# A change to a kernel

A Trainium2 kernel in Tile. Each change is traced through the code before it is run; then its result is given, and at the end why.

## The inputs

From the reference program:

~~~python
D_MODEL = 1024
BATCH = 1
SEQ = 2048
DEPTH = 1
CHUNK = 64
MIX_WIDTH = D_MODEL
RET_WIDTH = MIX_WIDTH // 2
RWKV_WIDTH = MIX_WIDTH - RET_WIDTH
RET_HEADS = 4
RET_HEAD_DIM = RET_WIDTH // RET_HEADS
RWKV_HEAD_DIM = 64
RWKV_HEADS = RWKV_WIDTH // RWKV_HEAD_DIM
DECAY_LORA = 64
AAA_LORA = 64
GATE_LORA = 128
RWKV_COLS = 3 * RWKV_WIDTH + DECAY_LORA + AAA_LORA + GATE_LORA
IN_COLS = 4 * RET_WIDTH + RWKV_COLS
N_GROUPS = 4
EXPERTS_PER_GROUP = 8
N_EXPERTS = N_GROUPS * EXPERTS_PER_GROUP
TOP_K = 2
D_EXPERT = 512
MOE_BLOCK = 128
ROPE_BASE = 10000.0
NORM_EPS = 1e-6
RET_GN_EPS = 1e-5
RWKV_GN_EPS = 64e-5
kernel_name = 'hymba_retnet_rwkv7_hiermoe_block'
_drawn_inputs = setup_inputs
def setup_inputs(seed: int = 0) -> dict:
    key = jax.random.key(seed)
    ks = jax.random.split(key, 24)
    L, D = DEPTH, D_MODEL
    nrm = lambda k, shape, s: jax.random.normal(k, shape, jnp.float32) * s
    return {
        'x': nrm(ks[0], (BATCH, SEQ, D), 1.0),
        'norm1_gain': 1.0 + nrm(ks[1], (L, D), 0.02),
        'w_in': nrm(ks[2], (L, D, IN_COLS), D ** -0.5),
        'ret_gn_gain': 1.0 + nrm(ks[3], (L, RET_WIDTH), 0.02),
        'rwkv_mu': jax.random.uniform(ks[4], (L, RWKV_COLS), jnp.float32),
        'rwkv_w0': nrm(ks[5], (L, RWKV_WIDTH), 0.5) + 0.5,
        'rwkv_w_up': nrm(ks[6], (L, DECAY_LORA, RWKV_WIDTH), 0.5 * DECAY_LORA ** -0.5),
        'rwkv_a0': nrm(ks[7], (L, RWKV_WIDTH), 0.5),
        'rwkv_a_up': nrm(ks[8], (L, AAA_LORA, RWKV_WIDTH), 0.5 * AAA_LORA ** -0.5),
        'rwkv_g_up': nrm(ks[9], (L, GATE_LORA, RWKV_WIDTH), GATE_LORA ** -0.5),
        'rwkv_k_k': 0.85 + nrm(ks[10], (L, RWKV_WIDTH), 0.05),
        'rwkv_k_a': 1.0 + nrm(ks[11], (L, RWKV_WIDTH), 0.05),
        'rwkv_r_k': nrm(ks[12], (L, RWKV_HEADS, RWKV_HEAD_DIM), 0.1),
        'rwkv_gn_gain': 1.0 + nrm(ks[13], (L, RWKV_WIDTH), 0.02),
        'w_out': nrm(ks[14], (L, MIX_WIDTH, D), MIX_WIDTH ** -0.5),
        'norm2_gain': 1.0 + nrm(ks[15], (L, D), 0.02),
        'w_route_group': nrm(ks[16], (L, D, N_GROUPS), D ** -0.5),
        'b_route_group': nrm(ks[17], (L, N_GROUPS), 0.01),
        'w_route_expert': nrm(ks[18], (L, D, N_EXPERTS), D ** -0.5),
        'b_route_expert': nrm(ks[19], (L, N_EXPERTS), 0.01),
        'w_gate': nrm(ks[20], (L, N_EXPERTS, D, D_EXPERT), D ** -0.5),
        'w_up': nrm(ks[21], (L, N_EXPERTS, D, D_EXPERT), D ** -0.5),
        'w_down': nrm(ks[22], (L, N_EXPERTS, D_EXPERT, D), D_EXPERT ** -0.5),
        'final_norm_gain': 1.0 + nrm(ks[23], (D,), 0.02),
    }
def setup_inputs(seed=0):
    import zlib
    import numpy as np
    out = dict(_drawn_inputs(seed))
    spreads = {}
    factors = {'ret_gn_gain': 13.111,
     'rwkv_k_k': 24.046,
     'rwkv_gn_gain': 14.589,
     'b_route_group': 24.42,
     'b_route_expert': 14.198,
     'final_norm_gain': 8.472,
     'norm2_gain': 4.261}
    for name, (base, spread) in spreads.items():
        noise = np.random.default_rng([zlib.crc32(name.encode()), seed]).standard_normal(out[name].shape)
        drawn = base * np.exp(spread * noise) if base else spread * noise
        out[name] = __import__('jax').numpy.asarray(drawn.astype(out[name].dtype))
    for name, factor in factors.items():
        out[name] = (out[name] * factor).astype(out[name].dtype)
    return out
~~~

## The kernel

This version passes the check below. Parts that the changes do not touch are left out, as marked.

~~~python
import math
from contextlib import ExitStack
import numpy as np
import concourse.bass as bass
import concourse.tile as tile
from concourse import mybir
F32 = mybir.dt.float32
F32R = mybir.dt.float32r
BF16 = mybir.dt.bfloat16
I32 = mybir.dt.int32
AF = mybir.ActivationFunctionType
ALU = mybir.AluOpType
AX = mybir.AxisListType
PSUM = bass.MemoryType.PSUM
DRAM = bass.MemoryType.DRAM
S = 2048
TS = 2176
D = 1024
G = 512
NG = S // G
SG = 256
C0 = math.exp(-0.5)
ADL, ADB, NXS = (0, 1), 0, 2
YB, TB, HB = (2, 1), 1, 13
PRI, PRW, PRF, PRC, PRO = 2000, 10000, 6000, 10000, 0
PB = (2,) * 6 + (1,) * 4
XPL = (1, 3, 5)
NAH = 0
NFS = 6
FB = (2, 2, 2, 2, 2, 2, 2, 1, 1)
NRAW, NSP = 7, ((4, 0, 0), (4, 0, 0), (4, 0, 0))
SPLITS = ("av ap av vp", "av ap av av", "av ap av vp")
PRP, PRQ, PRN, PRA, PRM, PRT = 2000, 7000, 8, 6, 0, 0
RSC = 128.0 ** -0.5
PC = {"mu": (0, 14), "w0": (14, 4), "a0": (18, 4), "k_k": (22, 4), "k_a": (26, 4), "r_k": (30, 4),
      "gn": (34, 4), "rgn": (38, 4)}
CC = {}
def _const_blob():
    p = np.arange(128)
    parts = []
    def add(name, a):
        a = np.asarray(a, np.float32).reshape(128, -1)
        off = sum(x.shape[1] for x in parts)
        CC[name] = (off, a.shape[1])
        parts.append(a)
    same = (p[:, None] // 64 == p[None, :] // 64).astype(np.float32)
    add("ident", np.eye(128))
# ... lines 48 to 58 left out
    for h in range(4):
        e = np.exp(lg[h] * np.abs(n - m))
        dm.append(np.where((m // 64) <= (n // 64), e, 0.0) * RSC)
    add("dmask", np.concatenate(dm, 1))
    add("qdec", np.stack([np.exp(lg[h] * (p + 1.0)) * RSC for h in range(4)], 1))
# ... lines 64 to 66 left out
def _xident():
    xi = np.zeros((4, 32, 8, 32), np.float32)
    for q in range(4):
        for r in range(8):
            xi[q, :, r, 4 * r + q] = 1.0
    return xi.reshape(128, 8, 32)
def _const_blob2():
    p = np.arange(128)
    off, parts = {}, []
    def add(name, a):
        a = np.asarray(a, np.float32)
        off[name] = (sum(x.shape[1] for x in parts), a.shape[1])
        parts.append(a)
    add("ident", np.eye(128))
    add("tris", (p[:, None] < p[None, :]))
# ... lines 82 to 89 left out
SPARE = np.tile((S + np.arange(TS) % 128).astype(np.float32).reshape(16, -1), (8, 1))
def _rope_tables():
    half = 64
    inv = np.float32(10000.0) ** (-(np.arange(half, dtype=np.float32)) / np.float32(half))
    inv = (10000.0 ** (-np.arange(half, dtype=np.float64) / half)).astype(np.float32)
    ang = (np.arange(S, dtype=np.float32)[None, :] * inv[:, None]).astype(np.float32)
    c, s = np.cos(ang.astype(np.float64)), np.sin(ang.astype(np.float64))
    return (np.concatenate([c, c], 0).astype(np.float32), np.concatenate([s, -s], 0).astype(np.float32))
def build(tc, A, out, dbg=None, phases=3):
    nc = tc.nc
    V, SC, GP, PE, SY = nc.vector, nc.scalar, nc.gpsimd, nc.tensor, nc.sync
    es = ExitStack()
    dram = es.enter_context(tc.tile_pool(name="dram", bufs=1, space=DRAM))
    pf_d = dram.tile([14, 128, S], F32, name="pf_d")
    mx_d = dram.tile([8, 128, S], F32, name="mx_d")
    h_d = dram.tile([S + 128, D], F32, name="h_d")
    xt_d = dram.tile([S, D], F32, name="xt_d")
    tab_d = dram.tile([32 * TS, 1], F32, name="tab_d")
    tw_d = dram.tile([32 * TS, 1], F32, name="tw_d")
    nl_d = dram.tile([16, 32, 32, 32], F32, name="nl_d")
    xl_d = dram.tile([16, 32, 32, 32], F32, name="xl_d")
    def mk(lab):
        if dbg is not None:
            dbg.setdefault("marks", []).append((lab, int(nc.get_next_instruction_name()[2:])))
    def mm(o, l, r, start=True, stop=True):
        PE.matmul(o, l, r, start=start, stop=stop)
    def rsqrt(pool, v, n, tag):
        y = pool.tile([128, n], F32, name=f"rs_y{n}", tag=f"rsy{n}")
        t = pool.tile([128, n], F32, name=f"rs_t{n}", tag=f"rst{n}")
        hx = pool.tile([128, n], F32, name=f"rs_h{n}", tag=f"rsh{n}")
        V.tensor_scalar(y.bitcast(I32), v.bitcast(I32), 1, None, op0=ALU.arith_shift_right)
        V.tensor_scalar(y.bitcast(I32), y.bitcast(I32), -1.0, float(0x5F3759DF), op0=ALU.mult, op1=ALU.add)
        V.tensor_scalar(hx, v, -0.5, None, op0=ALU.mult)
        for _ in range(3):
            V.tensor_tensor(t, y, y, op=ALU.mult)
            V.tensor_tensor(t, t, hx, op=ALU.mult)
            V.scalar_tensor_tensor(y, t, 1.5, y, op0=ALU.add, op1=ALU.mult)
        return y
    def split_w(hl, raw):
        SC.copy(hl[:, 0], raw)
        V.tensor_tensor(hl[:, 1], raw, hl[:, 0].bitcast(F32), op=ALU.subtract)
    def split_ps(ps, dst_h, dst_l):
        SC.copy(dst_h, ps)
        V.tensor_tensor(dst_l, ps, dst_h.bitcast(F32), op=ALU.subtract)
    rw, ga = ExitStack(), ExitStack()
    def opener(stack, side):
        return lambda n, b, **kw: stack.enter_context(tc.tile_pool(name=n, bufs=b, side=side, reuse_waits="tile", **kw))
    lp, gp = opener(rw, "left"), opener(ga, "right")
    tr, rp, sm, cp = lp("tr", 8), lp("rp", 1), lp("sm", 2), lp("cp", 1)
    pb, pr, py, pz = lp("pb", 2, space=PSUM), lp("pr", 1, space=PSUM), lp("py", 1, space=PSUM), lp("pz", 1, space=PSUM)
# ... lines 140 to 142 left out
    if True:
        cst = cp.tile([128, CST.shape[1]], F32, name="cst")
        SY.dma_start(cst, A["cst"])
        csg = gc.tile([128, CSG.shape[1]], F32, name="csg")
        SY.dma_start(csg, A["csg"])
        def cc(n, t=cst):
            o, w = CC[n]
            return t[:, o:o + w]
        ident, blk2, sel2, maskp = cc("ident"), cc("blk2"), cc("sel2"), cc("maskp")
        scanm, dmask, qdec, kdec = cc("scanm"), cc("dmask", csg), cc("qdec", csg), cc("kdec", csg)
        pcol = cp.tile([128, 42], F32, name="pcol")
        SY.dma_start(pcol, A["pcol"])
        def pcl(n, i):
            o, _ = PC[n]
            return pcol[:, o + i:o + i + 1]
        def pcr(n):
            o, w = PC[n]
            return pcol[:, o:o + w]
        pd = cp.tile([128, 14 + 4 * 4], F32, name="pd")
# ... lines 162 to 167 left out
        hrg = cp.tile([128, 4], F32, name="hrg")
        V.tensor_scalar(hrg, pcr("rgn"), 0.5, None, op0=ALU.mult)
        hrk = cp.tile([128, 4], F32, name="hrk")
        V.tensor_scalar(hrk, pcr("r_k"), 0.5, None, op0=ALU.mult)
        lw = cp.tile([128, 2, 512], F32, name="lw")
# ... lines 173 to 175 left out
        g1c = cp.tile([128, 8], F32, name="g1c")
        SY.dma_start(g1c, A["g1c"])
        prevc = cp.tile([128, 14], F32, name="prevc")
        V.memset(prevc, 0.0)
        epsn = cp.tile([128, 1], F32, name="epsn")
        V.memset(epsn, 1e-6)
        sbd = cp.tile([128, 4, 128], F32, name="sbd")
        V.memset(sbd, 0.0)
        srt = gc.tile([128, 4, 128], F32, name="srt")
        V.memset(srt, 0.0)
        inv_ = [cp.tile([128, 4, 2, 128], F32, name=f"inv{i}") for i in range(2)]
        for b_ in inv_:
            GP.memset(b_, 0.0)
        mbd = cp.tile([128, 4, 128], F32, name="mbd")
        GP.memset(mbd, 0.0)
        wbd = cp.tile([128, 4, 128], F32, name="wbd")
        GP.memset(wbd, 0.0)
        def soon():
            return tc.high_priority(offset=PRI)
        def wchunk(src):
            raw = wr.tile([128, 512], F32, name="wraw")
            SY.dma_start(raw, src)
            hl = wh.tile([128, 2, 512], F32R, name="whl")
            with soon():
                SC.copy(hl[:, 0], raw)
                V.tensor_tensor(hl[:, 1], raw, hl[:, 0].bitcast(F32), op=ALU.subtract)
            return hl
        def gemm_fm(i, nT):
            ps = pj.tile([128, 512], F32, name="pj")
            for kh in range(2):
                hl = wchunk(A["win"][i, :, kh * 512:(kh + 1) * 512])
                for k in range(4):
                    wa, wb = (hl[:, z, k * 128:(k + 1) * 128] for z in range(2))
                    n = nT[kh * 4 + k]
                    mm(ps, wa, n[:, 0], kh + k == 0, False)
                    mm(ps, wa, n[:, 1], False, False)
                    mm(ps, wb, n[:, 0], False, kh == 1 and k == 3)
            return ps
        def gemm_v(i, nT):
            ps = [pj.tile([128, 2, 256], F32, name="pj") for _ in range(2)]
            for kh in range(4):
                hl = wchunk(A["wv"][i, kh // 2, :, (kh % 2) * 512:(kh % 2 + 1) * 512])
                for q in range(2):
                    for z in range(2):
                        sl = slice((q * 2 + z) * 128, (q * 2 + z + 1) * 128)
                        for k in range(2):
                            wa, wb = (hl[:, y, k * 256:(k + 1) * 256] for y in range(2))
                            n = nT[kh * 2 + k]
                            mm(ps[q][:, z], n[:, 0, sl], wa, z + k + kh == 0, False)
# ... lines 225 to 227 left out
        XN = {}
        def norm_a(g):
            ss = sm.tile([128, 4, 2], F32, name="ss1")
            for tt in range(4):
                r0 = g * G + tt * 128
                if g == 0:
                    xr = ntp.tile([128, 2, 512], F32, name=f"nT{tt}")
                    SY.dma_start(xr.rearrange("p z c -> p (z c)"), A["x"][r0:r0 + 128, :])
                for hf in range(2):
                    if g == 0:
                        xt = xr[:, hf]
                    else:
                        xt = ev.tile([128, 512], F32, name="ev")
# ... lines 241 to 243 left out
            for k in range(8):
                xs.append(xp.tile([128, 512], F32, name=f"x{k}"))
                SY.dma_start(xs[k], A["xt"][k * 128:(k + 1) * 128, g * G:(g + 1) * G])
            v = sm.tile([128, 4], F32, name="v1")
# ... lines 248 to 250 left out
        def norm_b(g):
            (xs, rs), nT = XN.pop(g), []
            ps = pj.tile([128, 512], F32, name="pj")
            for tt in range(4):
                mm(ps[:, tt * 128:(tt + 1) * 128], rs[:, tt:tt + 1].to_broadcast([128, 128]), ident, tt == 0, tt == 3)
            rsb = ev.tile([128, 512], F32, name="ev")
            with soon():
                SC.copy(rsb, ps)
            for k in range(8):
                n = ntp.tile([128, 2, 512], F32R, name=f"nT{k}")
                with soon():
                    (GP if k in XPL else V).tensor_tensor(xs[k], xs[k], rsb, op=ALU.mult)
                    SC.activation(n[:, 0], xs[k], AF.Copy, scale=g1c[:, k:k + 1])
                    V.scalar_tensor_tensor(n[:, 1], xs[k], g1c[:, k:k + 1], n[:, 0].bitcast(F32),
                                           op0=ALU.mult, op1=ALU.subtract)
                nT.append(n)
            return nT
        def rwkv_proj(g, nT):
            for ti in (12, 13, 4, 5, 6, 7, 0, 1, 2, 3, 8, 9, 10, 11):
                ps = gemm_fm(12 + ti, nT)
                fo = ev.tile([128, 512], F32, name="ev")
# ... lines 272 to 279 left out
                elif ti == 13:
                    SC.activation(fo, fo, AF.Tanh, scale=0.5)
                    GP.tensor_scalar(fo, fo, 0.5, 0.5, op0=ALU.mult, op1=ALU.add)
                SY.dma_start(pf_d[ti, :, g * G:(g + 1) * G], fo)
        def head_center(y, nh, hd, eps, sq):
            y3 = y.rearrange("p (h d) -> p h d", h=nh)
            s1 = sm.tile([128, nh], F32, name=f"hs{nh}", tag=f"hs{nh}")
            V.tensor_reduce(s1, y3, axis=AX.X, op=ALU.add)
            V.tensor_scalar(s1, s1, -1.0 / hd, None, op0=ALU.mult)
            GP.tensor_tensor(y3, y3, s1[:, :, None].to_broadcast([128, nh, hd]), op=ALU.add)
            SC.activation(sq, y, AF.Square)
            v1 = sm.tile([128, nh], F32, name=f"hv{nh}", tag=f"hv{nh}")
            V.tensor_reduce(v1, sq.rearrange("p (h d) -> p h d", h=nh), axis=AX.X, op=ALU.add)
            V.tensor_scalar(v1, v1, 1.0 / hd, eps, op0=ALU.mult, op1=ALU.add)
            rs = rsqrt(sm, v1, nh, "hn")
            GP.tensor_tensor(y3, y3, rs[:, :, None].to_broadcast([128, nh, hd]), op=ALU.mult)
        ST, FN = {}, {}
        def rwkv_prep(u):
            t0 = u * 128
            mk(f'prep{u}')
            ar = rp.tile([128, 4, 2, 128], F32, name="ar", bufs=2)
            pt = rp.tile([128, 4, 2, 2, 128], F32, name="pt", bufs=2)
            bkt = rp.tile([128, 2, 512], F32, name="bkt", bufs=2)
            uv = rp.tile([128, 2, 512], F32, name="uv", bufs=2)
            bon = rp.tile([128, 4, 128], F32, name="bon", bufs=3)
            wc = rp.tile([128, 4, 2], F32, name="wc", bufs=2)
            def tmp(tag="tr", **kw):
                return tr.tile([128, 512], F32, name=tag, tag=tag, **kw)
            f3 = lambda x: x.rearrange("p (f t) -> p f t", f=4)
            c8 = lambda x: x.rearrange("p (c t) -> p c t", t=64)
            lo = tr.tile([128, 128], F32, name="lo", bufs=1)
            lg = tr.tile([128, 128], F32, name="lg", bufs=3)
# ... lines 312 to 316 left out
            psw = pb.tile([128, 4, 128], F32, name="pb")
            for i in range(4):
                mm(psw[:, i], lw[0:64, 0, i * 128:(i + 1) * 128], lo[0:64], i == 0, i == 3)
            psa = pb.tile([128, 4, 128], F32, name="pb")
# ... lines 321 to 334 left out
            pss = pb.tile([128, 8], F32, name="pb")
            for i in range(4):
                mm(pss, f3(kk2)[:, i], sel2[:, i * 8:(i + 1) * 8], i == 0, i == 3)
            inv8 = sm.tile([128, 8], F32, name="inv8")
# ... lines 339 to 341 left out
            psi = pb.tile([128, 4, 128], F32, name="pb")
# ... lines 343 to 350 left out
            bk = tr.tile([128, 8, 128], F32, name="bk", bufs=1)
# ... lines 352 to 364 left out
            psb = pb.tile([128, 4, 128], F32, name="pb")
            mm(psb.rearrange("p f t -> p (f t)"), blk2, rt)
            V.tensor_tensor(bon, psb, f3(vt), op=ALU.mult)
            psv = pb.tile([128, 512], F32, name="pb")
# ... lines 369 to 377 left out
            for i in range(0, 4, 2):
                for h in range(2):
                    hs = slice(h * 64, h * 64 + 64)
                    psp = pb.tile([128, 4, 128], F32, name="pb")
# ... lines 382 to 387 left out
                pst = pb.tile([128, 2, 2, 128], F32, name="pb")
# ... lines 389 to 397 left out
            ln = rp.tile([128, 32, 32], F32, name="ln")
            xl = rp.tile([128, 8, 32], F32, name="xl")
            tm = rp.tile([128, 80], F32, name="tm")
# ... lines 401 to 412 left out
        def rwkv_inv(u):
# ... lines 414 to 417 left out
            t1s = rp.tile([128, 4, 32], F32, name="t1s")
            t2s = rp.tile([128, 4, 32], F32, name="t2s")
# ... lines 420 to 427 left out
            ps = py.tile([128, 3, 4, 32], F32, name="psi")
# ... lines 429 to 440 left out
        def rwkv_chain(u):
# ... lines 442 to 444 left out
            for c in range(2):
                psr = pr.tile([128, 8, 64], F32, name="psr")
# ... lines 447 to 450 left out
                rs_ = rp.tile([128, 4, 64], F32, name="rs_")
# ... lines 452 to 454 left out
                if c == 0:
                    yt = tr.tile([128, 512], F32, name="yt", bufs=2)
                SC.copy(yt[c * 64:c * 64 + 64], psr[64:128].rearrange("p h v -> p (h v)"))
                psu = pz.tile([128, 4, 64], F32, name="psz")
# ... lines 459 to 463 left out
                pss_ = pz.tile([128, 4, 128], F32, name="psz")
# ... lines 465 to 470 left out
                psy = [q.tile([128, 4, 64], F32, name=n)[0:64] for q, n in ((pz, "psz"), (pr, "psr"))]
# ... lines 472 to 478 left out
        def rwkv_fin(u):
# ... lines 480 to 483 left out
            head_center(yt, 8, 64, 64e-5, py.tile([128, 512], F32, name="psi"))
            psn = py.tile([128, 4, 128], F32, name="psi")
# ... lines 486 to 490 left out
            psg = py.tile([128, 4, 128], F32, name="psi")
# ... lines 492 to 495 left out
        VT = {}
        def ret_head(g, h, nT, cs_t, sn_t):
            def rope(ps, nm):
                t1 = rk.tile([128, 512], F32, name=nm)
                t_2 = ev.tile([128, 512], F32, name="ev")
                with soon():
                    V.tensor_tensor(t1, ps, cs_t, op=ALU.mult)
                    V.tensor_tensor(t_2[0:64], ps[64:128], sn_t[64:128], op=ALU.mult)
                    V.tensor_tensor(t_2[64:128], ps[0:64], sn_t[0:64], op=ALU.mult)
                GP.tensor_tensor(t1, t1, t_2, op=ALU.add)
                return t1
            kT = rope(gemm_fm(4 + h, nT), "kT")
            qT = rope(gemm_fm(h, nT), "qT")
            gs = rk.tile([128, 512], F32, name="gs")
# ... lines 510 to 513 left out
            if h % 2 == 0:
                vtm = gc.tile([128, 4, 256], F32, name="vtm")
# ... lines 516 to 524 left out
        def core(g, h, kT, qT, gs, vtm):
# ... lines 526 to 528 left out
            pst = pk.tile([128, 4, 128], F32, name=pkn)
            for b in range(4):
                PE.transpose(pst[:, b], kT[:, b * 128:(b + 1) * 128], ident)
            ktm = rc.tile([128, 4, 128], F32, name="rc")
            SC.activation(ktm, pst, AF.Copy, scale=kdec[:, h:h + 1])
            pss = pk.tile([128, 4, 128], F32, name=pkn)
# ... lines 535 to 537 left out
            sT = rc.tile([128, 4, 128], F32, name="rc")
            V.tensor_tensor(sT, pss, dmask[:, None, h * 128:(h + 1) * 128].to_broadcast([128, 4, 128]), op=ALU.mult)
            psk = pk.tile([128, 4, 128], F32, name=pkn)
            for b in range(4):
                mm(psk[:, b], ktm[:, b], vtm[:, b, vs], b == 0, b == 3)
            sb = rc.tile([128, 4, 128], F32, name="rc")
# ... lines 544 to 547 left out
            psy = pk.tile([128, 512], F32, name=pkn)
# ... lines 549 to 551 left out
            y = rc.tile([128, 512], F32, name="rc")
            SC.activation(y, psy, AF.Copy, scale=qdec[:, h:h + 1])
            psy = pk.tile([128, 512], F32, name=pkn)
# ... lines 555 to 557 left out
            head_center(y, 4, 128, 1e-5, pk.tile([128, 512], F32, name=pkn))
            psn = pk.tile([128, 512], F32, name=pkn)
            for b in range(4):
                PE.transpose(psn[:, b * 128:(b + 1) * 128], y[:, b * 128:(b + 1) * 128], ident)
            mo = rc.tile([128, 512], F32, name="rc")
# ... lines 563 to 565 left out
        for g in range(NG):
# ... lines 567 to 590 left out
            cs_t = gc.tile([128, 512], F32, name="cs_t")
            sn_t = gc.tile([128, 512], F32, name="sn_t")
# ... lines 593 to 602 left out
    rwp, tpp, accl = lp("rwp", NRAW), lp("tpp", 2, space=PSUM), lp("accl", 3, space=PSUM)
    k2, s2, accr = kp("k2", 1), kp("s2", 2), kp("accr", 3, space=PSUM)
    mrp, wop7, wop, hxp, xhp, mtp = gp("mrp", 2), gp("wop7", 1), gp("wop", 1), gp("hxp", 3), gp("xhp", 2), gp("mtp", 2)
    if True:
        ct = k2.tile([128, CST2.shape[1]], F32, name="ct")
# ... lines 608 to 611 left out
        g2b = k2.tile([128, D], F32, name="g2b")
        SY.dma_start(g2b, A["g2"].broadcast_to([128, D]))
        wrt = k2.tile([128, 8, 36], F32, name="wrt")
        SY.dma_start(wrt, A["wr"])
        brt = k2.tile([128, 36], F32, name="brt")
        SY.dma_start(brt, A["br"].broadcast_to([128, 36]))
        wgt = k2.tile([128, 16, 2], F32, name="wgt")
        base = k2.tile([128, 32], F32, name="base")
        V.tensor_copy(base, eoff)
        g2c = k2.tile([128, 8], F32, name="g2c")
        SY.dma_start(g2c, A["g2c"])
        V.tensor_tensor(wrt, wrt, g2c[:, :, None].to_broadcast([128, 8, 36]), op=ALU.mult)
        fill = hxp.tile([128, 2, TS // 16], F32, name="w4")
        GP.memset(fill[:, 1], 0.0)
        SY.dma_start(fill[:, 0], A["spare"])
        for z, d in enumerate((tab_d, tw_d)):
# ... lines 628 to 630 left out
        wo = [(wop7 if k == 7 else wop).tile([128, 2, 1024], F32R, name=f"wo{k}") for k in range(8)]
        for k in range(7, -1, -1):
            for hf in range(2):
                raw = mrp.tile([128, 512], F32, name="mraw")
# ... lines 635 to 637 left out
        def w4(t):
            return rwp.tile([128, D], F32, name="raw") if t >= PRN else hxp.tile([128, D], F32, name="w4")
        def tile2(t):
            r0 = t * 128
            mT = []
            for z in range(1, -1, -1):
                raw = mrp.tile([128, 512], F32, name="mraw").rearrange("p (k t) -> p k t", k=4)
                SY.dma_start(raw, mx_d[z * 4:z * 4 + 4, :, r0:r0 + 128].rearrange("k p t -> p k t"))
                m = mtp.tile([128, 2, 4, 128], F32R, name="mT")
# ... lines 647 to 650 left out
            ps = [accr.tile([128, 512], F32, name="acc") for _ in range(2)]
# ... lines 652 to 663 left out
        def post(tiles):
            t0, n = tiles[0][0], len(tiles)
            ss = s2.tile([128, 2, 2], F32, name="ss")[:, 0:n]
            psl = tpp.tile([128, n, 36], F32, name="tp")
            for q, (t, hx) in enumerate(tiles):
                xT = []
                for hf in range(2):
                    ps = accl.tile([128, 4, 128], F32, name="acc") if t >= PRA else tpp.tile([128, 4, 128], F32, name="tp")
                    for k in range(4):
                        PE.transpose(ps[:, k], hx[:, (hf * 4 + k) * 128:(hf * 4 + k + 1) * 128], ident)
                    xT.append(xhp.tile([128, 4, 128], F32, name="xh"))
                    SC.copy(xT[hf], ps)
                for hf in range(2):
                    sq = xhp.tile([128, 512], BF16, name="sq", bufs=1)
                    SC.activation(sq, hx[:, hf * 512:(hf + 1) * 512], AF.Square, accum_out=ss[:, q, hf:hf + 1])
                SY.dma_start(h_d[t * 128:(t + 1) * 128, :], hx)
                for k in range(8):
                    mm(psl[:, q], xT[k // 4][:, k % 4], wrt[:, k], q + k == 0, q == n - 1 and k == 7)
            def sm_(nm, *shape, dt=F32, **kw):
                return s2.tile([128, 2, *shape], dt, name=nm, **kw)[:, 0:n]
            def over(x, m):
                return x[:, :, None].to_broadcast([128, n, m])
            def row(x, m):
                return x[:, None, :].to_broadcast([128, n, m])
# ... lines 688 to 694 left out
            def first(val, m_, iot, nm):
                m = sm_(nm + "m")
                V.tensor_reduce(m, val, axis=AX.X, op=ALU.max)
                eq = sm_(nm + "e", m_)
                V.tensor_tensor(eq, val, over(m, m_), op=ALU.is_equal)
                V.scalar_tensor_tensor(eq, eq, -64.0, row(iot, m_), op0=ALU.mult, op1=ALU.add)
                i = sm_(nm + "i")
                V.tensor_reduce(i, eq, axis=AX.X, op=ALU.min)
                V.tensor_tensor(eq, eq, over(i, m_), op=ALU.is_equal)
                return m, eq
# ... lines 705 to 717 left out
            oh = s2.tile([128, 2, 2, 32], F32, name="oh", bufs=1)[:, :, 0:n]
# ... lines 719 to 723 left out
            psc = tpp.tile([128, n + 1, 32], F32, name="tp")
            for q in range(n + 1):
                for i in range(min(q + 1, n)):
                    mm(psc[:, q], tris if i == q else ones, os_[:, i], q == 0, q == n and i == n - 1)
            ps_ = sm_("ps", 32, bufs=1)
            V.tensor_tensor(ps_, psc[:, 0:n], row(base, 32), op=ALU.add)
            V.tensor_tensor(base, base, psc[:, n], op=ALU.add)
            sl = s2.tile([128, 2, 2], F32, name="sl")[:, :, 0:n]
# ... lines 732 to 734 left out
            si = s2.tile([128, 2, 2], I32, name="si")[:, :, 0:n]
            V.tensor_copy(si, sl)
            for q in range(n):
                for j in range(2):
                    GP.indirect_dma_start(out=tab_d, out_offset=bass.IndirectOffsetOnAxis(ap=si[:, j, q:q + 1], axis=0),
                                          in_=tokv[:, t0 + q:t0 + q + 1], in_offset=None)
            ge = sm_("ge", 4)
# ... lines 742 to 752 left out
            for q in range(n):
                for j in range(2):
                    GP.indirect_dma_start(out=tw_d, out_offset=bass.IndirectOffsetOnAxis(ap=si[:, j, q:q + 1], axis=0),
                                          in_=wgt[:, t0 + q, j:j + 1], in_offset=None)
            for q, (t, hx) in enumerate(tiles):
# ... lines 758 to 760 left out
        for n in PB:
            tiles = []
            for _ in range(n):
                mk(f"wout{t}")
                tiles.append((t, tile2(t)))
                t += 1
            PEND.append(tiles)
            if len(PEND) > 1:
                mk(f"post{PEND[0][0][0]}")
                with tc.high_priority(offset=PRP):
                    post(PEND.pop(0))
        ET = mybir.EngineType
        MS = {ET.PE, ET.Activation, ET.DVE, ET.Pool}
        mk("post15")
        first = ExitStack()
        first.enter_context(tc.manual_schedule(engines={ET.DVE}))
        with tc.high_priority(offset=PRP):
            post(PEND.pop(0))
        wo_.close()
        gp = opener(p2, "right")
        hlp = lp("hlp", HB)
        xbp, hdp, htp, yop, xtp, tmp = gp("xbp", 1), gp("hdp", 1), gp("htp", 2), gp("yop", 2), gp("xtp", 2), gp("tmp", TB)
        xbs = [xbp.tile([128 - 64 * i, D], F32, name=f"xb{i}") for i in range(2)]
        hd1 = xbp.tile([64, 512], F32, name="hd1")
        for t in (*xbs, hd1):
            GP.memset(t, 0.0)
        zr = xbp.tile([128, 512], BF16, name="zr")
        GP.memset(zr, 0.0)
        RAW, LD = [], []
        def raw_load(src):
            raw = rwp.tile([128, D], F32, name="raw")
            ld = SY.dma_start(raw.rearrange("p (k c) -> p k c", k=src.shape[1]) if len(src.shape) == 3 else raw, src)
            if LD:
                tc.add_manual_dep(ld.ins, LD.pop().ins.name, mybir.DependencyInfo(
                    mybir.DependencyClass.Sync, mybir.DependencyReason.DATA))
            RAW.append(raw)
        def chunk(hi, lo):
            raw = RAW.pop(0)
            hl = hlp.tile([128, 2, 1024], F32R, name="hl")
            (SC.copy if hi is SC else hi.tensor_copy)(hl[:, 0], raw)
            lo.tensor_tensor(hl[:, 1], raw, hl[:, 0].bitcast(F32), op=ALU.subtract)
            return hl
        SPL = [[(V if a == "v" else SC, GP if b == "p" else V) for a, b in p.split()] for p in SPLITS]
        def stage_src(st):
            e, w = st
            if w < 2:
                src = A["wg" if w == 0 else "wu"][e]
                return [src[c * 256:(c + 1) * 256, :].rearrange("(k p) c -> p k c", p=128) for c in range(4)]
            return [A["wd"][e][c * 128:(c + 1) * 128, :] for c in range(4)]
        stages = [(0, 0), (0, 1)]
        for e in range(1, 32):
            stages += [(e, 0), (e, 1), (e - 1, 2)]
        stages.append((31, 2))
        SRC = [(si, c, s_) for si, st in enumerate(stages) for c, s_ in enumerate(stage_src(st))]
        CH = {si: [] for si in range(len(stages))}
        NL = [0, 0]
        def loads(n):
            while NL[0] < min(n, len(SRC)):
                raw_load(SRC[NL[0]][2])
                NL[0] += 1
        def splits(n, first=False):
            for _ in range(n):
                if NL[1] < len(SRC):
                    si, c, _s = SRC[NL[1]]
                    CH[si].append(chunk(*((SC, V) if first else SPL[stages[si][1]][c])))
                    NL[1] += 1
                    if not first:
                        loads(NL[1] + NRAW)
        loads(NRAW)
        splits(NFS, True)
        first.close()
        mk("tab")
        tb, tw = ([k2.tile([32, 128 - 64 * b], F32, name=f"{n}{b}") for b in range(2)] for n in ("tb", "tw"))
# ... lines 834 to 836 left out
        def turned(x, dt, nm):
            n, m = x.shape
            ps = tpp.tile([m, n], F32, name="tp")
            PE.transpose(ps, x, ident[0:n, 0:n])
            y = k2.tile([m, n], dt, name=nm)
            V.tensor_copy(y, ps)
            return y
        ti = [turned(tb[b], I32, f"ti{b}") for b in range(2)]
        ws = [turned(tw[b], F32, f"ws{b}") for b in range(2)]
        cnt = k2.tile([1, 4, 32], F32, name="cnt")
# ... lines 847 to 852 left out
        cni = k2.tile([1, 3, 32], I32, name="cni")
        V.tensor_copy(cni, cnt[:, 1:4])
        anyf = k2.tile([1, 1], F32, name="anyf")
        V.tensor_reduce(anyf, cnt[:, 3], axis=AX.X, op=ALU.add)
        anyi = k2.tile([1, 1], I32, name="anyi")
        V.tensor_copy(anyi, anyf)
        ET = mybir.EngineType
        TP, XT, FL = [tpp.tile([128, 512], F32, name="tp") for _ in range(2)], {}, {}
        for p_ in TP:
            V.memset(p_, 0.0)
        def tp():
            TP.reverse()
            return TP[0]
        def flag(eng, e):
            if (eng, e) not in FL:
                FL[eng, e] = eng.value_load(cni[0:1, 0, e:e + 1], min_val=0, max_val=1)
            return FL[eng, e]
        def more(eng, e):
            return tc.Switch({ET.PE if eng is PE else ET.Pool: flag(eng, e)}, n=2)
        def gather(b, e):
            def go():
                return GP.indirect_dma_start(out=xbs[b], out_offset=None, in_=xt_d,
                                             in_offset=bass.IndirectOffsetOnAxis(ap=ti[b][:, e:e + 1], axis=0),
                                             bounds_check=S - 1, oob_is_err=False)
            if b == 0:
                return go()
            for arm in more(GP, e):
                if arm == 1:
                    go()
        def idle(ps):
            mm(ps[:, 0:8], zr[:, 0:128], zr[:, 0:8])
        def turn(e, hf):
            if hf == 0:
                XT[0, e] = xtp.tile([128, 2, 8, 128], F32R, name="xT0", bufs=2)
            xT = XT[0, e]
            ps = tp().rearrange("p (k t) -> p k t", k=4)
            hs = slice(hf * 4, hf * 4 + 4)
            for k in range(4):
                PE.transpose(ps[:, k], xbs[0][:, (hf * 4 + k) * 128:(hf * 4 + k + 1) * 128], ident)
            split_ps(ps, xT[:, 0, hs], xT[:, 1, hs])
        def turn64(src, n, e, nm, pool, **kw):
            xT = pool.tile([128, n, 128], F32R, name=nm, **kw)
            p0 = tp()
            ps = p0.rearrange("p (k t) -> p k t", t=64)[:, 0:n]
            for arm in more(PE, e):
                if arm == 1:
                    for k in range(n):
                        PE.transpose(ps[:, k], src[:, k * 128:(k + 1) * 128], ident[0:64, 0:64])
                else:
                    idle(p0)
            split_ps(ps, xT[:, :, 0:64], xT[:, :, 64:128])
            return xT
        def turn1(e):
            XT[1, e] = turn64(xbs[1], 8, e, "xT1", xtp, bufs=1)
            if e + 1 < 32:
                gather(1, e + 1)
        PS, HT, HD = {}, {}, []
        def pair(ps, lhs, hl, wa_of, nk):
            for k in range(nk):
                wa, wb = wa_of(hl, k)
                if k == 0:
                    mm(ps, lhs[:, k], wa, True, False)
                mm(ps[0:64], lhs[:, k, 0:64], wb, False, False)
                if k:
                    mm(ps, lhs[:, k], wa, False, k == nk - 1)
        def w_in(hl, k):
            return (hl[k // 2][:, z, (k % 2) * 512:(k % 2 + 1) * 512] for z in range(2))
        def w_dn(n):
            return lambda hl, k: (hl[k][:, z, n * 512:(n + 1) * 512] for z in range(2))
        def mms(st, hl, pss, half):
            e, w = st
            n = 4 if w < 2 else 2
            for k in range(half * n, half * n + n):
                first, last = k == 0, k == 2 * n - 1
                if w < 2:
                    wa, wb = w_in(hl, k)
                    xT = XT[0, e]
                    mm(pss[0], xT[:, 0, k], wa, first, False)
                    mm(pss[0], xT[:, 1, k], wa, False, False)
                    mm(pss[0], xT[:, 0, k], wb, False, last)
                else:
                    hT = HT[2 * e]
                    for n_ in range(2):
                        wa, wb = w_dn(n_)(hl, k)
                        mm(pss[n_], hT[:, 0, k], wa, first, False)
                        mm(pss[n_], hT[:, 1, k], wa, False, False)
                        mm(pss[n_], hT[:, 0, k], wb, False, last)
        def mms64(st, hl, pss):
            e, w = st
            if w < 2:
                pair(pss[0], XT[1, e], hl, w_in, 8)
            else:
                for n in range(2):
                    pair(pss[n], HT[2 * e + 1], hl, w_dn(n), 4)
        def rows64(ps, dst, w=None):
            t = tmp.tile([64, 512], F32, name="lo64")
            SC.copy(t, ps[64:128])
            if w is None:
                V.tensor_tensor(dst, ps[0:64], t, op=ALU.add)
            else:
                V.tensor_tensor(t, ps[0:64], t, op=ALU.add)
                SC.activation(dst, t, AF.Copy, scale=w)
        GT = {}
        def gate(i):
            pg = PS.pop((i, 0))[0]
            if i % 2 == 0:
                hd = hdp.tile([128, 512], F32, name="hd0")
                SC.activation(hd, pg, AF.Silu)
            else:
                hd = hd1
                rows64(pg, hd)
                SC.activation(hd, hd, AF.Silu)
            GT[i] = hd
        def hidden(i):
            hd, pu = GT.pop(i), PS.pop((i, 1))[0]
            if i % 2 == 0:
                V.tensor_tensor(hd, hd, pu, op=ALU.mult)
            else:
                up = tmp.tile([64, 512], F32, name="up")
                rows64(pu, up)
                V.tensor_tensor(hd, hd, up, op=ALU.mult)
            HD.append((i, hd))
        def hidden_turn(i, hd):
            if i % 2 == 0:
                ps = tp().rearrange("p (k t) -> p k t", k=4)
                for k in range(4):
                    PE.transpose(ps[:, k], hd[:, k * 128:(k + 1) * 128], ident)
                HT[i] = htp.tile([128, 2, 4, 128], F32R, name="hT0")
                split_ps(ps, HT[i][:, 0], HT[i][:, 1])
            else:
                HT[i] = turn64(hd, 4, i // 2, "hT1", htp)
        def result(i):
            e, b = divmod(i, 2)
            pn = PS.pop((i, 2))
            yo = yop.tile([64 if b else 128, D], F32, name=f"yo{b}", bufs=YB[b])
            for n in range(2):
                o, w = yo[:, n * 512:(n + 1) * 512], ws[b][:, e:e + 1]
                if b:
                    rows64(pn[n], o, w)
                else:
                    SC.activation(o, pn[n], AF.Copy, scale=w)
            ADD.append((SI[0] + ADL[b], b, e, yo))
        def add_result(b, e, yo):
            if b == 0:
                add_rows(yo, ti[0][:, e:e + 1])
            else:
                for arm in more(GP, e):
                    if arm == 1:
                        add_rows(yo, ti[1][:, e:e + 1])
        def add_rows(y, idx):
            GP.indirect_dma_start(out=h_d, out_offset=bass.IndirectOffsetOnAxis(ap=idx, axis=0), in_=y, in_offset=None,
                                  bounds_check=S + 127, compute_op=ALU.add)
        ADD, SI = [], [0]
        def evict(st):
            e, w = st
            for b in range(2):
                i = 2 * e + b
                if w == 0:
                    gate(i)
                if w == 1:
                    hidden(i)
                if w == 2:
                    result(i)
                    HT.pop(i)
        mk("moe")
        g0 = gather(0, 0)
        gather(1, 0)
        LD.append(g0)
        loads(NL[1] + NRAW)
        for hf in range(2):
            turn(0, hf)
        gather(0, 1)
        turn1(0)
        AL, na = [accl.tile([128, 512], F32, name="acc") for _ in range(3)], 0
        for p_ in AL:
            V.memset(p_, 0.0)
        with tc.manual_schedule(engines=MS):
            def adds(si):
                while ADD and ADD[0][0] <= si:
                    add_result(*ADD.pop(0)[1:])
            for si, st in enumerate(stages):
                SI[0] = si
                e, w = st
                if si:
                    evict(stages[si - 1])
                if si == len(stages) - 4:
                    gfb = k2.tile([128, D], F32, name="gfb", tag="g2b")
                    SC.dma_start(gfb, A["gf"].broadcast_to([128, D]))
                hl = CH.pop(si)
                nps = 2 if w == 2 else 1
                PS[(2 * e, w)] = [accr.tile([128, 512], F32, name="acc") for _ in range(nps)]
                PS[(2 * e + 1, w)] = [AL[(na + i) % 3] for i in range(nps)]
                na += nps
                n0, n1, n2 = NSP[w]
                n0 += si < NXS
                if ADB:
                    adds(si)
                splits(n0)
                if not ADB:
                    adds(si)
                for half in range(2):
                    mms(st, hl, PS[(2 * e, w)], half)
                    if w == 1 and e + 1 < 32:
                        turn(e + 1, half)
                    elif w == 2 and half and e < 30:
                        turn1(e + 2)
                    elif HD:
                        hidden_turn(*HD.pop(0))
                    if si == 2 and half:
                        turn1(1)
                    splits(n1 if half == 0 else n2)
                if w == 1 and e + 2 < 32:
                    gather(0, e + 2)
                pz_ = PS[(2 * e + 1, w)]
                for arm in more(PE, e):
                    if arm == 1:
                        mms64(st, hl, pz_)
                    else:
                        for p_ in pz_:
                            idle(p_)
            evict(stages[-1])
            adds(len(stages) + 9)
        mk("over")
        nov = nc.values_load(anyi[0:1, 0:1], min_val=0, max_val=32)
        with tc.If(nov > 0):
            with tc.For_i(0, 32, 1) as e:
                nb = nc.values_load(cni[0:1, 2, bass.ds(e, 1)], min_val=0, max_val=15)
                with tc.For_i(0, nb, 1) as j:
                    tc_ = s2.tile([128, 2], F32, name="tc_")
                    for z, d in enumerate((tab_d, tw_d)):
                        SY.dma_start(tc_[:, z:z + 1], d[bass.ds(e * TS + j * 128 + 192, 128), :])
                    to = s2.tile([128, 1], I32, name="to")
                    V.tensor_copy(to, tc_[:, 0:1])
                    xb = xbs[0]
                    GP.indirect_dma_start(out=xb, out_offset=None, in_=xt_d,
                                          in_offset=bass.IndirectOffsetOnAxis(ap=to, axis=0),
                                          bounds_check=S - 1, oob_is_err=False)
                    xT = xtp.tile([128, 8, 128], F32, name="xT1", bufs=1)
                    for hf in range(2):
                        ps = tp().rearrange("p (k t) -> p k t", k=4)
                        for k in range(4):
                            PE.transpose(ps[:, k], xb[:, (hf * 4 + k) * 128:(hf * 4 + k + 1) * 128], ident)
                        V.tensor_copy(xT[:, hf * 4:hf * 4 + 4], ps)
                    pgu = [accr.tile([128, 512], F32, name="acc") for _ in range(2)]
                    for m, wn in enumerate(("wg", "wu")):
                        for k in range(8):
                            w = xtp.tile([128, 2, 8, 128], F32, name="xT0").rearrange("p z k t -> p (z k t)")[:, 0:512]
                            SY.dma_start(w, A[wn][bass.ds(e, 1), k * 128:(k + 1) * 128, :].rearrange("o p c -> (o p) c"))
                            mm(pgu[m], xT[:, k], w, k == 0, k == 7)
                    hd = hdp.tile([128, 512], F32, name="hd0")
                    SC.activation(hd, pgu[0], AF.Silu)
                    V.tensor_tensor(hd, hd, pgu[1], op=ALU.mult)
                    ps = tp().rearrange("p (k t) -> p k t", k=4)
                    for k in range(4):
                        PE.transpose(ps[:, k], hd[:, k * 128:(k + 1) * 128], ident)
                    hT = htp.tile([128, 4, 128], F32, name="hT1")
                    V.tensor_copy(hT, ps)
                    py_ = AL[0:2]
                    for k in range(4):
                        w = xtp.tile([128, 2, 8, 128], F32, name="xT0").rearrange("p z k t -> p (z k t)")[:, 0:D]
# ... lines 1113 to 1115 left out
                    yo = yop.tile([128, D], F32, name="yo0")
                    for n in range(2):
                        V.tensor_scalar(yo[:, n * 512:(n + 1) * 512], py_[n], tc_[:, 1:2], None, op0=ALU.mult)
                    add_rows(yo, to)
        mk("fin")
        t0 = 0
        for NB in FB:
            ss = s2.tile([128, NB], F32, name=f"ssf{NB}")
            HF = []
            for i in range(NB):
                t = t0 + i
                ht = hlp.tile([128, 2, D], F32, name="hl")
                HF.append(ht[:, 0])
                SY.dma_start(HF[i], h_d[t * 128:(t + 1) * 128, :])
                SC.activation(ht[:, 1], HF[i], AF.Square, accum_out=ss[:, i:i + 1])
# ... lines 1131 to 1136 left out
            t0 += NB
        if dbg is not None:
            for k, dr in (("mx", mx_d), ("h", h_d), ("pf", pf_d)):
                if k in dbg:
# ... lines 1141 to 1164 left out
def kernel(**inputs):
# ... lines 1166 to 1170 left out
    for name, a in prepare(inputs).items():
        arrays[f"in_{name}_dram"] = a
        aps[name] = nc.dram_tensor(f"in_{name}_dram", a.shape, mybir.dt.from_np(a.dtype), kind="ExternalInput").ap()
    out = nc.dram_tensor("out_0_dram", (S, D), F32, kind="ExternalOutput").ap()
# ... lines 1175 to 1179 left out
~~~

## The check

Each version is built for the chip and then run in the instruction-level simulator with its race detector on. The run must end, and the outputs must be finite and agree with the reference within bounds. A version can fail by a data race, a semaphore race, a deadlock, NaN or inf, wrong values, a read of memory that it has not written, or a refusal by the build. The simulator fills memory that was never written with NaN and refuses most reads of bytes that still belong to an earlier tile. Tile gives a tile its slot at its first write; tiles of one tag take their slots in the order in which the code first writes them, while other ready work may be reordered; a deadlock over slots is found when the kernel is built.

## Change 1, to the kernel above

~~~diff
--- before.py
+++ after.py
@@ -20,15 +20,16 @@
 NG = S // G
 SG = 256
 C0 = math.exp(-0.5)
-ADL, ADB, NXS = (0, 1), 0, 2
-YB, TB, HB = (2, 1), 1, 13
+ADL, ADB, NXS = (0, 1), 0, 0
+SB = 0
+YB, TB, HB = (2, 2), 2, 11
 PRI, PRW, PRF, PRC, PRO = 2000, 10000, 6000, 10000, 0
 PB = (2,) * 6 + (1,) * 4
 XPL = (1, 3, 5)
 NAH = 0
 NFS = 6
 FB = (2, 2, 2, 2, 2, 2, 2, 1, 1)
-NRAW, NSP = 7, ((4, 0, 0), (4, 0, 0), (4, 0, 0))
+NRAW, NSP = 8, ((4, 0, 0), (4, 0, 0), (4, 0, 0))
 SPLITS = ("av ap av vp", "av ap av av", "av ap av vp")
 PRP, PRQ, PRN, PRA, PRM, PRT = 2000, 7000, 8, 6, 0, 0
 RSC = 128.0 ** -0.5
@@ -867,8 +868,9 @@
             if (eng, e) not in FL:
                 FL[eng, e] = eng.value_load(cni[0:1, 0, e:e + 1], min_val=0, max_val=1)
             return FL[eng, e]
-        def more(eng, e):
-            return tc.Switch({ET.PE if eng is PE else ET.Pool: flag(eng, e)}, n=2)
+        ENG = {PE: ET.PE, SC: ET.Activation, V: ET.DVE, GP: ET.Pool}
+        def more(e, *engs):
+            return tc.Switch({ENG[x]: flag(x, e) for x in engs}, n=2)
         def gather(b, e):
             def go():
                 return GP.indirect_dma_start(out=xbs[b], out_offset=None, in_=xt_d,
@@ -876,7 +878,7 @@
                                              bounds_check=S - 1, oob_is_err=False)
             if b == 0:
                 return go()
-            for arm in more(GP, e):
+            for arm in more(e, GP):
                 if arm == 1:
                     go()
         def idle(ps):
@@ -894,13 +896,13 @@
             xT = pool.tile([128, n, 128], F32R, name=nm, **kw)
             p0 = tp()
             ps = p0.rearrange("p (k t) -> p k t", t=64)[:, 0:n]
-            for arm in more(PE, e):
+            for arm in more(e, PE, SC, V):
                 if arm == 1:
                     for k in range(n):
                         PE.transpose(ps[:, k], src[:, k * 128:(k + 1) * 128], ident[0:64, 0:64])
+                    split_ps(ps, xT[:, :, 0:64], xT[:, :, 64:128])
                 else:
                     idle(p0)
-            split_ps(ps, xT[:, :, 0:64], xT[:, :, 64:128])
             return xT
         def turn1(e):
             XT[1, e] = turn64(xbs[1], 8, e, "xT1", xtp, bufs=1)
@@ -953,25 +955,24 @@
                 V.tensor_tensor(t, ps[0:64], t, op=ALU.add)
                 SC.activation(dst, t, AF.Copy, scale=w)
         GT = {}
-        def gate(i):
-            pg = PS.pop((i, 0))[0]
-            if i % 2 == 0:
-                hd = hdp.tile([128, 512], F32, name="hd0")
-                SC.activation(hd, pg, AF.Silu)
+        def gate(e, b):
+            pg = PS.pop((2 * e + b, 0))[0]
+            if b == 0:
+                GT[e] = hdp.tile([128, 512], F32, name="hd0")
+                SC.activation(GT[e], pg, AF.Silu)
             else:
-                hd = hd1
-                rows64(pg, hd)
-                SC.activation(hd, hd, AF.Silu)
-            GT[i] = hd
-        def hidden(i):
-            hd, pu = GT.pop(i), PS.pop((i, 1))[0]
-            if i % 2 == 0:
+                rows64(pg, hd1)
+                SC.activation(hd1, hd1, AF.Silu)
+        def hidden(e, b):
+            pu = PS.pop((2 * e + b, 1))[0]
+            if b == 0:
+                hd = GT.pop(e)
                 V.tensor_tensor(hd, hd, pu, op=ALU.mult)
+                HD.append((2 * e, hd))
             else:
                 up = tmp.tile([64, 512], F32, name="up")
                 rows64(pu, up)
-                V.tensor_tensor(hd, hd, up, op=ALU.mult)
-            HD.append((i, hd))
+                V.tensor_tensor(hd1, hd1, up, op=ALU.mult)
         def hidden_turn(i, hd):
             if i % 2 == 0:
                 ps = tp().rearrange("p (k t) -> p k t", k=4)
@@ -981,9 +982,8 @@
                 split_ps(ps, HT[i][:, 0], HT[i][:, 1])
             else:
                 HT[i] = turn64(hd, 4, i // 2, "hT1", htp)
-        def result(i):
-            e, b = divmod(i, 2)
-            pn = PS.pop((i, 2))
+        def result(e, b):
+            pn = PS.pop((2 * e + b, 2))
             yo = yop.tile([64 if b else 128, D], F32, name=f"yo{b}", bufs=YB[b])
             for n in range(2):
                 o, w = yo[:, n * 512:(n + 1) * 512], ws[b][:, e:e + 1]
@@ -991,12 +991,13 @@
                     rows64(pn[n], o, w)
                 else:
                     SC.activation(o, pn[n], AF.Copy, scale=w)
-            ADD.append((SI[0] + ADL[b], b, e, yo))
+            HT.pop(2 * e + b)
+            return yo
         def add_result(b, e, yo):
             if b == 0:
                 add_rows(yo, ti[0][:, e:e + 1])
             else:
-                for arm in more(GP, e):
+                for arm in more(e, GP):
                     if arm == 1:
                         add_rows(yo, ti[1][:, e:e + 1])
         def add_rows(y, idx):
@@ -1005,15 +1006,23 @@
         ADD, SI = [], [0]
         def evict(st):
             e, w = st
-            for b in range(2):
-                i = 2 * e + b
-                if w == 0:
-                    gate(i)
-                if w == 1:
-                    hidden(i)
-                if w == 2:
-                    result(i)
-                    HT.pop(i)
+            r = (gate, hidden, result)[w](e, 0)
+            if w == 2:
+                ADD.append((SI[0] + ADL[0], 0, e, r))
+        def rest(st, hl):
+            e, w = st
+            pz_ = PS[2 * e + 1, w]
+            for arm in more(e, PE, SC, V):
+                if arm == 1:
+                    mms64(st, hl, pz_)
+                    r = (gate, hidden, result)[w](e, 1)
+                else:
+                    for p_ in pz_:
+                        idle(p_)
+            if w == 1:
+                HD.append((2 * e + 1, hd1))
+            if w == 2:
+                ADD.append((SI[0] + ADL[1], 1, e, r))
         mk("moe")
         g0 = gather(0, 0)
         gather(1, 0)
@@ -1045,11 +1054,12 @@
                 na += nps
                 n0, n1, n2 = NSP[w]
                 n0 += si < NXS
-                if ADB:
-                    adds(si)
-                splits(n0)
-                if not ADB:
-                    adds(si)
+                splits(min(n0, SB))
+                if si:
+                    rest(stages[si - 1], HLP)
+                HLP = hl
+                splits(n0 - min(n0, SB))
+                adds(si)
                 for half in range(2):
                     mms(st, hl, PS[(2 * e, w)], half)
                     if w == 1 and e + 1 < 32:
@@ -1063,14 +1073,8 @@
                     splits(n1 if half == 0 else n2)
                 if w == 1 and e + 2 < 32:
                     gather(0, e + 2)
-                pz_ = PS[(2 * e + 1, w)]
-                for arm in more(PE, e):
-                    if arm == 1:
-                        mms64(st, hl, pz_)
-                    else:
-                        for p_ in pz_:
-                            idle(p_)
             evict(stages[-1])
+            rest(stages[-1], HLP)
             adds(len(stages) + 9)
         mk("over")
         nov = nc.values_load(anyi[0:1, 0:1], min_val=0, max_val=32)
~~~

### Trace

1. The diff, hunk by hunk.
- Constants: NXS 2 to 0, new SB = 0, YB (2,1) to (2,2), TB 1 to 2, HB 13 to 11, NRAW 7 to 8. Touches tags `hl`, `raw`, `yo1`, `lo64`, `up`.
- `more(e, *engs)`: a Switch over several engines, one flag register each.
- `gather`, `add_result`: argument order only.
- `turn64`: Switch on PE, SC and V, with `split_ps` moved into arm 1. Tags `xT1`, `hT1`, banks `TP`.
- `gate`, `hidden`, `result`: take (e, b); `hd1` named directly; `result` returns `yo`.
- `evict` does b = 0 only; new `rest` does `mms64` plus the b = 1 eviction inside one Switch, banks `AL`.
- Stage loop: `rest(stages[si - 1], HLP)` follows the b = 0 evict, then `splits`, then `adds`; the old tail `mms64` is gone; one closing `rest`.

2. Does HB = 11 hold the chunks now that a stage's weights live longer? After `splits(NFS, True)`, chunks 0 to 5 exist. Stage 0: `splits(0)`, no rest, `splits(4)` writes 6 to 9, ten slots used. Stage 1: `rest` for stage 0 reads 0 to 3, then chunks 10 to 13 are written; 10 takes the eleventh slot, and 11 needs the slot of chunk 0, whose last reader was just emitted. Stage s: chunks 4s+6 to 4s+9 take the slots of 4s-5 to 4s-2; all of them at most 4s-1, last read in `rest(s-1)` or earlier. No slot waits for a later instruction.

3. Are the chunks of each stage there at `hl = CH.pop(si)`? Stage s needs up to 4s+3; written before it are 6+4s. The stages count 2 + 93 + 1 = 96, giving 384 chunks; `if NL[1] < len(SRC)` stops the tail. At s = 95, 380 to 383 are ready.

4. Raw loads with NRAW 8: `loads(NRAW)` puts eight in flight; `w4` uses `raw` for t = 8 to 15, eight tiles, and the final `post` is emitted before the loads. Each later split frees one and `loads(NL[1] + NRAW)` adds one. At "moe", 6 + 8 = 14 loads against six splits: eight outstanding. The manual dependency from `g0` falls on load 8, which `gather(0, 0)` does not need. No cycle.

5. Space: `hl` falls by 2 × 8 KiB; `raw` gains 4, `yo1` 4, `lo64` and `up` 2 each. The expert phase shrinks by 4 KiB. In the w_out phase only `raw` grows, by 4 KiB; the printed pools there (raw 32, `wo` 64, `w4` 12, `mT` 8, `mraw` 4, `xh` and `sq` 5) leave wide room below the roughly 208 KiB the Trainium skill gives as usable; some s2 tiles and scopes are in left-out lines.

6. Is `XT[1, e]` still alive when the delayed `mms64` reads it, with `xT1` at bufs=1? Stage 2 is (1,0): its `rest` does (0,1), last reader of XT[1,0]; `turn1(1)` comes at its second half. In general, stage (e,2) begins with `rest` of (e+1,1), then `turn1(e+2)` in half 1. `turn1(31)` is at stage 91, (29,2), after `rest` of (30,1). The delayed reader precedes every overwrite.

7. Does `hd1` get overwritten before its transposes? Stage 2: `rest((0,1))` appends (1, hd1); half 0 turns item 0, half 1 turns item 1. Stage 3: `rest((1,0))` writes `hd1` through `gate(1, 1)`. Middle: at (e-1,2), half 0 turns 2e and half 1 is taken by `turn1`; 2e+1 is turned in half 0 of (e+1,0); the next gate write is in `rest` at (e+1,1). End: stage 94, (30,2), has e = 30, so `e < 30` fails and half 1 turns 63. `HD` order is 2e, then 2e+1, since evict precedes rest.

8. Is `HT[2e+1]` made before `rest((e,2))`? It is made at (e+1,0), or at stage 94 for e = 31; the readers run at (e+2,0), or after stage 95. `HT.pop(2e + b)` in `result` happens after `mms64` in the same arm. `result(e, 0)` pops only the even entry. Keys match.

9. PSUM. `PS[(2e,w)]` uses `accr` with three slots; evict precedes the new allocation. `AL` rotates by `na`: stage 4, (0,2), has na = 4, so banks 1 and 2; stage 5 has na = 6, bank 0. Each `rest` fills and drains its banks before the next `rest` writes any. `pair` begins with start True on the full bank at k = 0; the first `ps[0:64]` product follows it. The Trainium skill says `first_mm` clears the whole bank's bits over the written quadrants, so stale sums in an idle expert's bank do not survive.

10. Could arm 0 leave a reader of something unwritten? In arm 0, `xT1`, `hT1`, `yo1`, `up` and `lo64` stay unwritten. Their readers, `mms64`, the odd evictions and the `add_rows` of b = 1, all sit in arm 1 of the same `cni[0:1, 0, e:e+1]` flag. `hd1` is read by transposes only in arm 1. So a skipped write always has a skipped read. `hd1` was also zeroed at the start.

11. Is `r` bound at `if w == 2`? The Python loop traces both arms, as `turn64` did, so arm 1 binds it. `HLP = hl` is set at si = 0 before any `rest`. `adds` pops (s,0), then (s+1,1) one stage later, and the last call drains. `yo1` with two slots has the older add emitted well before reuse.

12. Can the new Switch on PE, SC and V make a cycle? Engine order is program order under `manual_schedule`. In `rest`, PE waits for earlier splits and `xT1`; SC and V then wait for that PE work; splits come after and wait for `raw` and freed `hl`. The Pool halves of the splits come before `adds`, which need `yo` already emitted. Every wait points backwards. Flags on SC and V come from `flag(x, e)`, evaluated outside any arm, and `cni` is written before; each engine needs as many registers as PE already did.

13. Semaphore counts across arms with unequal work on SC and V are generated by the builder; the code writes no explicit increments or waits. Arm 0 holds nothing for SC or V; the balancing is not visible here, which is the remaining doubt. The operands are unchanged: SC and V read PSUM at `ps[64:128]` and `ps[0:64]` as before, and Pool touches none of it.

14. Weighing: no fault follows from the printed lines. The riskiest new access is the delayed `mms64` reading `xT1` and old `hl` chunks; `rest(stages[si - 1], HLP)` standing before `splits` and `turn1` closes it. The next risk is tiles first written inside a multi-engine arm. The forecast is a pass, with the builder's handling of that Switch as the main reservation.

Verdict before the run: it passes the check (chance of passing: 73 in 100).

### Result

The version passed the check.

## Why change 1 passed

A near version deadlocked:

~~~text
DeadlockException: Deadlock detected!
Tile hl_15920 (needed by I-15921, InstTensorCopy from kernel.py::800) is waiting for a slot of tag 'hl' (without tag= or offset=, a tile's tag is its name) of pool 'hlp' (bufs=11); all of that tag's slots are held by hl_15690, hl_15693, hl_15696, hl_15699, hl_15702, hl_15705, hl_15868, hl_15873, hl_15878, hl_15883, hl_15915.
Tile raw_15923 (needed by I-15924, InstDMACopy from kernel.py::792) is waiting for a slot of tag 'raw' (without tag= or offset=, a tile's tag is its name) of pool 'rwp' (bufs=8); all of that tag's slots are held by raw_15784, raw_15786, raw_15788, raw_15871, raw_15876, raw_15881, raw_15886, raw_15918.
[cut]
~~~

From that version to this one:

~~~diff
--- before.py
+++ after.py
@@ -22,4 +22,5 @@
 C0 = math.exp(-0.5)
 ADL, ADB, NXS = (0, 1), 0, 0
+SB = 0
 YB, TB, HB = (2, 2), 2, 11
 PRI, PRW, PRF, PRC, PRO = 2000, 10000, 6000, 10000, 0
@@ -1054,8 +1055,9 @@
                 n0, n1, n2 = NSP[w]
                 n0 += si < NXS
-                splits(n0)
+                splits(min(n0, SB))
                 if si:
                     rest(stages[si - 1], HLP)
                 HLP = hl
+                splits(n0 - min(n0, SB))
                 adds(si)
                 for half in range(2):
~~~

The easiest place to break is the 11-slot `hl` tag, because the change delays each stage's `mms64` until `rest(stages[si - 1], HLP)` in the next stage. Here `SB = 0` makes `splits(min(n0, SB))` write nothing, so that `rest` is emitted before `splits(n0 - min(n0, SB))`. In stage 1, chunk 10 takes the last free slot and chunk 11 reuses that of chunk 0, whose last reader is then already in program order.

The near version ran `splits(n0)` with n0 = 4 before `rest`. By then chunks 0 to 9 stood in `hl`, chunk 10 filled it, and chunk 11 needed chunk 0's slot, whose last readers, the `mms64` of stage 0, came behind it in a Switch that also runs on `V`, the engine of the blocked copy. The message fits this count: six holders, hl_15690 to hl_15705, then four, hl_15868 to hl_15883, then hl_15915. The blocked I-15921 is an InstTensorCopy, as chunk 11 should be: it is c = 3 of stage (1, 0), and "vp" gives `V` the copy. raw_15923 waits as a consequence, its slot likely being held by the raw tile of that blocked split.

The rule is that, on an engine listed in `manual_schedule`, a slot must not wait for a reader emitted behind the waiting write, be it on that engine or in a Switch that also runs on that engine. It comes from the code's order under `manual_schedule` together with the message.

The trace in hindsight. Step 2 decided it: chunks 4s+6 to 4s+9 reuse the slots of 4s-5 to 4s-2, all read by `rest` of stage s-1 or earlier.

Step 8 is false in one case: "the readers run at (e+2,0), or after stage 95". For e = 30 the `rest` of (30,2) runs in stage 95, which is (31,2). `HT[61]` was made at (31,0), so the conclusion stands.

These counts hold on recount: 96 stages, 384 chunks, `na` = 4 at stage 4, stage 91 for `turn1(31)`.

Step 12's register claim and step 13's balancing of semaphores over unequal arms rested on the builder. The pass settles both for the build and the simulator only; a chip run is not run.

To carry over. When, under `manual_schedule`, a change delays the last reader of a rotating tag and also cuts its slots, count for the first stages which old slot each new write takes, and check that that slot's last reader is emitted before the write.
